# A change to a kernel

A Trainium2 kernel in Tile. Each change is traced through the code before it is run; then its result is given, and at the end why.

## The reference

~~~python
import math
import jax, jax.numpy as jnp
from jax import lax
import numpy as np
D_MODEL = 1024
BATCH = 1
SEQ = 2048
DEPTH = 1
D_MIX = D_MODEL
MLA_HEADS = 8
MLA_NOPE = 64
MLA_ROPE = 32
MLA_V = 64
MLA_WIDTH = MLA_HEADS * MLA_V
Q_LORA = 256
KV_LORA = 128
ROPE_THETA = 10000.0
Q_BLOCK = 128
CHUNK = 128
G_HEADS = 8
G_WIDTH = D_MIX - MLA_WIDTH
G_HEAD_DIM = G_WIDTH // G_HEADS
D_IN = Q_LORA + KV_LORA + MLA_ROPE + MLA_WIDTH + 3 * G_WIDTH
DN_ALPHA = (2.0 * DEPTH) ** 0.25
DN_BETA = (8.0 * DEPTH) ** -0.25
EPS = 1e-5
kernel_name = "hybrid_mla_gmlp_parallel_deepnorm"
def _rmsnorm(x, g):
    xf = x.astype(jnp.float32)
    y = xf * lax.rsqrt(jnp.mean(xf * xf, axis=-1, keepdims=True) + EPS)
    return (y * g.astype(jnp.float32)).astype(x.dtype)
def _layernorm(x, g, b):
    xf = x.astype(jnp.float32)
    mu = jnp.mean(xf, axis=-1, keepdims=True)
    var = jnp.mean(jnp.square(xf - mu), axis=-1, keepdims=True)
    y = (xf - mu) * lax.rsqrt(var + EPS)
    return (y * g.astype(jnp.float32) + b.astype(jnp.float32)).astype(x.dtype)
def _rope(t, positions):
    half = MLA_ROPE // 2
    inv_freq = 1.0 / (ROPE_THETA ** (jnp.arange(half, dtype=jnp.float32) / half))
    ang = positions.astype(jnp.float32)[..., None] * inv_freq
    cos = jnp.cos(ang)[:, :, None, :].astype(t.dtype)
    sin = jnp.sin(ang)[:, :, None, :].astype(t.dtype)
    t1, t2 = t[..., :half], t[..., half:]
    return jnp.concatenate([t1 * cos - t2 * sin, t1 * sin + t2 * cos], axis=-1)
def _causal_attention(q, k, v):
    b, s, h, dqk = q.shape
    dv = v.shape[-1]
    nb = s // Q_BLOCK
    scale = 1.0 / math.sqrt(dqk)
    qb = q.reshape(b, nb, Q_BLOCK, h, dqk).transpose(1, 0, 2, 3, 4)
    kpos = jnp.arange(s)
    def one_block(args):
        qi, i = args
        sc = jnp.einsum('bqhd,bkhd->bhqk', qi, k).astype(jnp.float32) * scale
        qpos = i * Q_BLOCK + jnp.arange(Q_BLOCK)
        mask = kpos[None, :] <= qpos[:, None]
        sc = jnp.where(mask[None, None], sc, -jnp.inf)
        p = jax.nn.softmax(sc, axis=-1).astype(v.dtype)
        return jnp.einsum('bhqk,bkhd->bqhd', p, v)
    o = lax.map(one_block, (qb, jnp.arange(nb)))
    return o.transpose(1, 0, 2, 3, 4).reshape(b, s, h, dv)
def setup_inputs(seed: int = 0) -> dict:
    key = jax.random.key(seed)
    ks = jax.random.split(key, 16)
    f32 = jnp.float32
    x = jax.random.normal(ks[0], (BATCH, SEQ, D_MODEL), f32)
    positions = jnp.broadcast_to(jnp.arange(SEQ, dtype=jnp.int32)[None, :], (BATCH, SEQ))
    w_in = jax.random.normal(ks[1], (D_MODEL, D_IN), f32) * D_MODEL ** -0.5
    q_norm_g = 1.0 + 0.02 * jax.random.normal(ks[2], (Q_LORA,), f32)
    w_uq = jax.random.normal(ks[3], (Q_LORA, MLA_HEADS * (MLA_NOPE + MLA_ROPE)), f32) * Q_LORA ** -0.5
    kv_norm_g = 1.0 + 0.02 * jax.random.normal(ks[4], (KV_LORA,), f32)
    w_ukv = jax.random.normal(ks[5], (KV_LORA, MLA_HEADS * (MLA_NOPE + MLA_V)), f32) * KV_LORA ** -0.5
    sgu_norm_g = 1.0 + 0.02 * jax.random.normal(ks[6], (G_WIDTH,), f32)
    sgu_norm_b = 0.02 * jax.random.normal(ks[7], (G_WIDTH,), f32)
    w_spatial = jax.random.normal(ks[8], (G_HEADS, CHUNK, CHUNK), f32) * CHUNK ** -0.5
    b_spatial = 1.0 + 0.02 * jax.random.normal(ks[9], (G_HEADS, CHUNK), f32)
    w_out = jax.random.normal(ks[10], (D_MIX, D_MODEL), f32) * (D_MIX ** -0.5) * DN_BETA
    ln_g = 1.0 + 0.02 * jax.random.normal(ks[11], (D_MODEL,), f32)
    ln_b = 0.02 * jax.random.normal(ks[12], (D_MODEL,), f32)
    return {"x": x, "positions": positions, "w_in": w_in, "q_norm_g": q_norm_g,
            "w_uq": w_uq, "kv_norm_g": kv_norm_g, "w_ukv": w_ukv,
            "sgu_norm_g": sgu_norm_g, "sgu_norm_b": sgu_norm_b,
            "w_spatial": w_spatial, "b_spatial": b_spatial, "w_out": w_out,
            "ln_g": ln_g, "ln_b": ln_b}
def _hybrid_mixer(h, positions, w_in, q_norm_g, w_uq, kv_norm_g, w_ukv,
                  sgu_norm_g, sgu_norm_b, w_spatial, b_spatial, w_out):
    b, s, _ = h.shape
    proj = jnp.einsum('bsd,de->bse', h, w_in)
    splits = np.cumsum([Q_LORA, KV_LORA, MLA_ROPE, MLA_WIDTH, G_WIDTH, G_WIDTH]).tolist()
    c_q, c_kv, k_rope, z_a, u, v = jnp.split(proj, splits, axis=-1)[:6]
    z_b = proj[..., splits[-1]:]
    q = jnp.einsum('bsr,re->bse', _rmsnorm(c_q, q_norm_g), w_uq)
    q = q.reshape(b, s, MLA_HEADS, MLA_NOPE + MLA_ROPE)
    q_nope, q_rope = q[..., :MLA_NOPE], _rope(q[..., MLA_NOPE:], positions)
    kv = jnp.einsum('bsr,re->bse', _rmsnorm(c_kv, kv_norm_g), w_ukv)
    kv = kv.reshape(b, s, MLA_HEADS, MLA_NOPE + MLA_V)
    k_nope, val = kv[..., :MLA_NOPE], kv[..., MLA_NOPE:]
    k_r = jnp.broadcast_to(_rope(k_rope[:, :, None, :], positions), (b, s, MLA_HEADS, MLA_ROPE))
    qf = jnp.concatenate([q_nope, q_rope], axis=-1)
    kf = jnp.concatenate([k_nope, k_r], axis=-1)
    attn = _causal_attention(qf, kf, val).reshape(b, s, MLA_WIDTH)
    out_a = attn * jax.nn.silu(z_a)
    u = jax.nn.gelu(u, approximate=False)
    v = _layernorm(jax.nn.gelu(v, approximate=False), sgu_norm_g, sgu_norm_b)
    nc = s // CHUNK
    vc = v.reshape(b, nc, CHUNK, G_HEADS, G_HEAD_DIM)
    causal = jnp.tril(jnp.ones((CHUNK, CHUNK), dtype=bool))
    w_s = jnp.where(causal[None], w_spatial, 0.0).astype(v.dtype)
    sv = jnp.einsum('hts,bcshd->bcthd', w_s, vc) + b_spatial.T[None, None, :, :, None]
    sgu = u * sv.reshape(b, s, G_WIDTH)
    out_b = sgu * jax.nn.silu(z_b)
    merged = jnp.concatenate([out_a, out_b], axis=-1)
    return jnp.einsum('bse,ed->bsd', merged, w_out)
def reference(x, positions, w_in, q_norm_g, w_uq, kv_norm_g, w_ukv,
              sgu_norm_g, sgu_norm_b, w_spatial, b_spatial, w_out, ln_g, ln_b):
    h = x
    for _ in range(DEPTH):
        y = _hybrid_mixer(h, positions, w_in, q_norm_g, w_uq, kv_norm_g, w_ukv,
                          sgu_norm_g, sgu_norm_b, w_spatial, b_spatial, w_out)
        h = _layernorm(DN_ALPHA * h + y, ln_g, ln_b)
    return h
_first_inputs = setup_inputs
def setup_inputs(seed=0):
    import zlib
    import numpy as np
    out = dict(_first_inputs(seed))
    spreads = {}
    factors = {'q_norm_g': 8.0,
     'w_uq': 2.752,
     'kv_norm_g': 8.0,
     'sgu_norm_g': 8.0,
     'sgu_norm_b': 8.0,
     'b_spatial': 8.0,
     'ln_g': 2.828,
     'ln_b': 2.887}
    for name, (base, spread) in spreads.items():
        noise = np.random.default_rng([zlib.crc32(name.encode()), seed]).standard_normal(out[name].shape)
        drawn = base * np.exp(spread * noise) if base else spread * noise
        out[name] = __import__('jax').numpy.asarray(drawn.astype(out[name].dtype))
    for name, factor in factors.items():
        out[name] = (out[name] * factor).astype(out[name].dtype)
    return out
_narrow_inputs = setup_inputs
def setup_inputs(seed=0):
    out = dict(_narrow_inputs(seed))
    wider = {'sgu_norm_g': 9.92, 'sgu_norm_b': 9.84, 'b_spatial': 7.05, 'ln_g': 3.18, 'ln_b': 3.18}
    for name, times in wider.items():
        mean = out[name].mean()
        out[name] = (mean + times * (out[name] - mean)).astype(out[name].dtype)
    return out
_drawn_inputs = setup_inputs
def setup_inputs(seed=0):
    import zlib
    import numpy as np
    out = dict(_drawn_inputs(seed))
    spreads = {}
    factors = {}
    for name, (base, spread) in spreads.items():
        noise = np.random.default_rng([zlib.crc32(name.encode()), seed]).standard_normal(out[name].shape)
        drawn = base * np.exp(spread * noise) if base else spread * noise
        out[name] = __import__('jax').numpy.asarray(drawn.astype(out[name].dtype))
    for name, factor in factors.items():
        out[name] = (out[name] * factor).astype(out[name].dtype)
    return out
~~~

## The kernel

This version passes the check below. Parts that the changes do not touch are left out, as marked.

~~~python
import math
from contextlib import ExitStack
import concourse.bass as bass
import concourse.tile as tile
from concourse import bass_utils, mybir
from concourse.masks import make_identity
from concourse._compat import with_exitstack
F32 = mybir.dt.float32
F32R = mybir.dt.float32r
BF16 = mybir.dt.bfloat16
I32 = mybir.dt.int32
AF = mybir.ActivationFunctionType
ALU = mybir.AluOpType
AX = mybir.AxisListType
P = 128
S = 2048
D = 1024
KT = D // P
H = 8
NOPE, ROPE, DV = 64, 32, 64
DQK = NOPE + ROPE
QL, KVL = 256, 128
GW = 512
NB = S // P
NT = S // 512
EPS = 1e-5
ALPHA = 2.0 ** 0.25
SCALE = 1.0 / math.sqrt(DQK)
NEG = -1e30
# ... lines 30 to 35 left out
def _inv_two_pi_parts(n):
    from fractions import Fraction
    rest = Fraction(15915494309189533576888376337251436203445964574046, 10 ** 50)
    parts = []
    for _ in range(n):
        e = math.floor(math.log2(float(rest)))
        q = Fraction(2) ** (e - 10)
        k = int(rest / q)
        parts.append(float(k * q))
        rest -= k * q
    return parts
@with_exitstack
def hybrid_layer_kernel(ctx: ExitStack, tc: tile.TileContext, xT, x, pos, w_feat, w_v, w_c,
                        w_uq, w_uk, w_uv, g_c, sgu_g, sgu_b, w_spT, b_sp,
                        w_out, ln_g, ln_b, out):
# ... lines 51 to 62 stand in the diff
    ps_b = ctx.enter_context(tc.tile_pool(name="ps_b", bufs=2, space=PSUM))
    ps_c = ctx.enter_context(tc.tile_pool(name="ps_c", bufs=2, space=PSUM))
# ... lines 65 to 74 stand in the diff
        eng.tensor_tensor(out=out_, in0=a, in1=b, op=ALU.subtract)
    def bank_a():
        return ps_a.tile([P, 512], F32, name="bank_a")
    def bank_b():
        return ps_b.tile([P, 512], F32, name="bank_b")
    def bank_c():
        return ps_c.tile([P, 512], F32, name="bank_c")
    def rsqrt(y, v, t):
        yi, ti = y.bitcast(I32), t.bitcast(I32)
        dve.tensor_scalar(out=ti, in0=v.bitcast(I32), scalar1=1, scalar2=None,
                          op0=ALU.logical_shift_right)
        dve.tensor_scalar(out=yi, in0=ti, scalar1=-1.0, scalar2=float(0x5F3759DF),
                          op0=ALU.mult, op1=ALU.add)
        for _ in range(3):
            dve.tensor_tensor(out=t, in0=y, in1=y, op=ALU.mult)
            dve.scalar_tensor_tensor(out=t, in0=t, scalar=-0.5, in1=v, op0=ALU.mult, op1=ALU.mult)
# ... lines 91 to 97 stand in the diff
    sin_t = sb.tile([P, NB, 16], F32, name="sin_t")
    ring = sb.tile([P, 6 * 2048], F32R, name="ring")
    xbuf = sb.tile([P, 4 * 4096], F32R, name="xbuf")
    def area16(shape, dt, name):
        return sb.tile(shape, dt, name=name, tag="area16")
    def area12(shape, name):
        return sb.tile(shape, F32R, name=name, tag="area12")
    def raw2k(shape):
        return sb.tile(shape, F32, name="raw", tag="raw", bufs=5)
    def consts_early():
        make_identity(nc, ident)
# ... lines 109 to 115 stand in the diff
                           compare_op=ALU.is_ge, fill=NEG, base=0, channel_multiplier=1)
        pool.memset(f(zo[:, 0:64]), 0.0)
        pool.memset(f(zo[:, 64:128]), 1.0)
        pool.memset(f(zo[:, 128:192]), 0.0)
    pools = {}
    att = {"ph": [xbuf[:, 10240 + i * 512:10752 + i * 512] for i in range(4)]}
    def t2_tile(shape, dt, name, bufs):
        return pools["t2"].tile(shape, dt, name=name, tag=name, bufs=bufs)
    def load_kv_w():
        wkv = att["wkv"] = area12([P, 2, 2, 512], "wkv")
        for i, src in enumerate((w_uk, w_uv)):
            raw = raw2k([P, 512])
            sp.dma_start(out=raw, in_=src)
            act.copy(out=wkv[:, i, 0], in_=raw)
            sub(dve, wkv[:, i, 1], raw, f(wkv[:, i, 0]))
    kt = [ring[0:DQK + 1, i * 4096:(i + 1) * 4096].rearrange("p (c s) -> p c s", c=2) for i in range(3)]
    q1 = xbuf[0:DQK + 1, 12288:16384].rearrange("p (c s) -> p c s", c=2)
    zo_ = [zo[:, 0:128], zo[:, 64:192]]
    def qs_(h):
# ... lines 135 to 142 stand in the diff
        for c in range(2):
            sp.dma_start(out=f(kt[i][NOPE:DQK, c, :]), in_=kr_d[c])
        pool.memset(f(kt[i][DQK:DQK + 1, 0, :]), 1.0)
    def v_init(b):
        pool.memset(f(vt[:, b, :, 128:192]), 1.0)
    def k_unit(pr_, st):
        ss = slice(st * 512, (st + 1) * 512)
        cs = slice(pr_ * P, (pr_ + 1) * P)
        xps = bank_c()
        for i, (w, c) in enumerate(((0, 0), (1, 0), (0, 1))):
            pe.matmul(xps, att["wkv"][:, 0, w, cs], ckv[:, c, ss], start=(i == 0), stop=(i == 2))
        for e in range(2):
            k_ = kslot(2 * pr_ + e)
            rows = slice(64 * e, 64 * e + 64)
            act.copy(out=k_[0:64, 0, ss], in_=xps[rows])
            sub(dve, k_[0:64, 1, ss], xps[rows], f(k_[0:64, 0, ss]))
    def v_unit(g, b):
        bs = slice(b * P, (b + 1) * P)
        cs = slice(g * 256, (g + 1) * 256)
        xps = bank_c()
        for i, (c, w) in enumerate(((0, 0), (0, 1), (1, 0))):
            pe.matmul(xps[:, :256], ckv[:, c, bs], att["wkv"][:, 1, w, cs], start=(i == 0), stop=(i == 2))
        src = xps[:, 0:256].rearrange("p (g e d) -> p g e d", g=2, d=64)
        hi = vt[:, b, :, 64:320].rearrange("p g (e d) -> p g e d", e=2)[:, :, :, 0:64]
# ... lines 167 to 175 stand in the diff
        bounds = list(range(0, end, 512))
        if len(bounds) > 1 and end - bounds[-1] < 256:
            bounds[-1] -= 128
        return [(lo, bounds[c + 1] if c + 1 < len(bounds) else max(end, 256)) for c, lo in enumerate(bounds)]
    def max_unit(h, qb, c):
        if h not in mx:
            mx[h] = sb.tile([P, NB, 4], F32, name="mxt", tag="mxt", bufs=2)
            pool.memset(mx[h], NEG)
        q_, k_ = qs_(h), kslot(h)
        end = (qb + 1) * P
        ch = max_chunks(qb)
        lo, hi = ch[c]
        last = c + 1 == len(ch)
        xps = bank_c()
# ... lines 190 to 198 stand in the diff
        mm_ = sb.tile([P, NB], F32, name="mrow", tag="mrow", bufs=2)
        dve.tensor_reduce(out=mm_[:, 0:n], in_=mx[h][:, b0:b0 + n], axis=AX.X, op=ALU.max)
        xps = bank_c()
        pe.transpose(xps[0:n, 0:P], mm_[:, 0:n], ident)
        ms = sb.tile([NB, P], F32R, name="mst", tag="mst", bufs=2)
        act.mul(out=ms[0:n], in_=xps[0:n, 0:P], mul=-1.0)
        sp.dma_start(out=f(qs_(h)[DQK:DQK + 1, 0, b0 * P:(b0 + n) * P]), in_=f(ms[0:n]))
    def max_units(h, qt):
        u = [(lambda qb=qb, c=c: max_unit(h, qb, c)) for qb in range(4 * qt, 4 * qt + 4)
             for c in range(len(max_chunks(qb)))]
        return u + [lambda: m_finish(h, qt)]
    def prep(h):
        u = [lambda: q_load(h)]
        if h % 2 == 0:
            u += [(lambda st=st: k_unit(h // 2, st)) for st in range(NT)]
        for qt in range(NT):
            u += max_units(h, qt)
        return u
    def v_units(g):
        return [(lambda b=b: v_unit(g, b)) for b in range(NB)]
    pair = {}
    def finish(h, qt, a_ps, b_ps):
        pr_, e = divmod(h, 2)
        own, oth = slice(64 * e, 64 * e + 64), slice(64 - 64 * e, 128 - 64 * e)
        ts = slice(qt * 512, (qt + 1) * 512)
        if e == 0:
            pair[qt] = t2_tile([P, 512], F32, "opair", 4)
        o_ = pair[qt]
        bsb = t2_tile([P, 512], F32, "bsb", 2)
        act.copy(out=o_[own], in_=a_ps[oth])
        act.copy(out=bsb, in_=b_ps)
# ... lines 230 to 237 stand in the diff
            zt = raw2k([P, 512])
            sp.dma_start(out=zt, in_=za_d[pr_, :, ts])
            rb = t2_tile([P, 512], F32, "rb", 2)
            for i in range(2):
                sp.dma_start(out=rb[64 * i:64 * i + 64], in_=r_d[h - 1 + i, qt:qt + 1, :].broadcast_to([64, 512]))
# ... lines 243 to 248 stand in the diff
        units = []
# ... lines 250 to 286 stand in the diff
                        st_['acc'] = t2_tile([P, 512], F32, "acc", 2)
# ... lines 288 to 315 stand in the diff
                    units[i - SKEW][2](units[i - SKEW][1])
            seq.append(u)
        return seq
    with ExitStack() as ph1:
        c1 = ph1.enter_context(tc.tile_pool(name="c1", bufs=1))
        tp = ph1.enter_context(tc.tile_pool(name="tp", bufs=1))
        wr = ring.rearrange("p (s c k n) -> p s c k n", s=6, c=2, k=KT)
        wr_h, wr_l = wr[:, :, 0], wr[:, :, 1]
        xv = xbuf.rearrange("p (t c k n) -> p t c k n", t=2, c=2, k=KT)
        def tmp(shape, dt=F32, name="tmp"):
            return tp.tile(shape, dt, name=name, tag="tmp2k", bufs=12)
        def small(shape, name, bufs=3):
            return tp.tile(shape, F32, name=name, tag=name, bufs=bufs)
        def load_w(slot, src):
            for q in range(2):
                ks = slice(4 * q, 4 * q + 4)
                raw = raw2k([P, 4, P])
# ... lines 333 to 335 left out
        def load_wide(k, src, n, eng):
            raw = raw2k([P, 4, n])
# ... lines 338 to 340 left out
        def load_x(st, k):
            t = st % 2
            raw = raw2k([P, 512])
# ... lines 344 to 358 left out
        def load_spatial():
            wsp = area12([P, 2, H, P], "wsp")
            for hh in range(2):
                hs = slice(4 * hh, 4 * hh + 4)
                raw = raw2k([P, 4, P])
# ... lines 364 to 370 left out
        def load_uq():
            uq = area12([P, 2, 2, 768], "uq")
            for k in range(2):
                for c0, n in ((0, 512), (512, 256)):
                    raw = raw2k([P, n])
# ... lines 376 to 422 left out
        def tok_mm(dst, st, j, n, cols, ks=range(KT)):
# ... lines 424 to 439 left out
        def sgu_norm(gv):
# ... lines 441 to 444 left out
            sm = small([P, 3], "sm")
# ... lines 446 to 456 left out
        def sgu_mix(vh, vl, wsp, gate, ts):
            for half in range(2):
                sg = bank_b().rearrange("p (a b) -> p a b", a=2)
                for a2 in range(2):
                    pr_ = 2 * half + a2
                    cs = slice(pr_ * P, (pr_ + 1) * P)
# ... lines 463 to 465 left out
                for e in range(2):
                    rows = slice(64 * e, 64 * e + 64)
                    dve.tensor_tensor(out=gate[rows, 2 * half:2 * half + 2, ts], in0=sg[rows, :, e * P:(e + 1) * P],
                                      in1=bsp_bc[rows, 2 * half:2 * half + 2], op=ALU.add)
        def c_norm(mm, b):
            st6 = small([P, 2, 6], "cst6")
            mv = small([P, 2, 2], "cmv")
            sm = small([P, 3, 2], "csm")
# ... lines 474 to 489 left out
            for i, (a, c) in enumerate(((t1, co), (t2, si), (t1, si), (t2, co))):
                dve.tensor_tensor(out=rt[:, i, :], in0=a, in1=c, op=ALU.mult)
            sub(dve, cn[:, 384:400], rt[:, 0, :], rt[:, 1, :])
            dve.tensor_tensor(out=cn[:, 400:416], in0=rt[:, 2, :], in1=rt[:, 3, :], op=ALU.add)
            return cn
        def c_turn(cn, b, cq):
            tt = bank_c().rearrange("p (a b) -> p a b", a=4)
            for i in range(3):
                pe.transpose(tt[:, i, :], cn[:, i * P:(i + 1) * P], ident)
            pe.transpose(tt[0:32, 3, :], cn[:, 384:416], ident)
            js = slice((b % 4) * P, (b % 4 + 1) * P)
            bs = slice(b * P, (b + 1) * P)
            act.copy(out=cq[:, 0, :, js], in_=tt[:, 0:2, :])
            sub(dve, cq[:, 1, :, js], tt[:, 0:2, :], f(cq[:, 0, :, js]))
            act.copy(out=ckv[:, 0, bs], in_=tt[:, 2, :])
            sub(dve, ckv[:, 1, bs], tt[:, 2, :], f(ckv[:, 0, bs]))
            krs = tp.tile([32, 2, P], F32R, name="krs", tag="krs", bufs=2)
# ... lines 507 to 520 stand in the diff
            for k in range(2):
                for i, (a, w) in enumerate(((0, 0), (0, 1), (1, 0))):
                    pe.matmul(mm[:, :256], cq[:, a, k, js], uq[:, w, k, 512:768],
                              start=(k == 0 and i == 0), stop=(k == 1 and i == 2))
            qv = mm[:, 0:256].rearrange("p (h r) -> p h r", r=32)
            rt = tmp([P, 4, 8, 16], name="qrt")
            qr = tmp([P, 8, 32], name="qr")
            co = cos_t[:, b:b + 1, :].broadcast_to([P, 8, 16])
            si = sin_t[:, b:b + 1, :].broadcast_to([P, 8, 16])
            t1, t2 = qv[:, :, 0:16], qv[:, :, 16:32]
            for i, (a, c) in enumerate(((t1, co), (t2, si), (t1, si), (t2, co))):
                dve.tensor_tensor(out=rt[:, i], in0=a, in1=c, op=ALU.mult)
            sub(pool, qr[:, :, 0:16], rt[:, 0], rt[:, 1])
            pool.tensor_tensor(out=qr[:, :, 16:32], in0=rt[:, 2], in1=rt[:, 3], op=ALU.add)
            return qr.rearrange("p h r -> p (h r)")
        def q_nope(cq, uq, pr_, ss):
            mm = bank_a()
            cs = slice(pr_ * P, (pr_ + 1) * P)
            for k in range(2):
# ... lines 540 to 546 stand in the diff
            units = []
            def rope_mm(j):
                qr[j] = q_rope_mm(cq, uq, 4 * st + j)
            def rope_turn(g):
# ... lines 551 to 557 stand in the diff
            for g in range(2):
                units.append(lambda g=g: rope_turn(g))
            return units
        def feat_act(c, mm):
            tt = tmp([P, 512], name="act_t")
            act.activation(out=tt, in_=mm, func=AF.Gelu if 4 <= c < 8 else AF.Silu)
            return tt
        def feat_out(c, st, tt, gate):
            ss = slice(st * 512, (st + 1) * 512)
            if c < 8:
                gg = gate[:, c % 4, (st % 2) * 512:(st % 2 + 1) * 512]
                if c < 4:
                    pool.tensor_tensor(out=gg, in0=gg, in1=tt, op=ALU.mult)
                else:
                    pool.tensor_tensor(out=tt, in0=gg, in1=tt, op=ALU.mult)
                    sp.dma_start(out=ob_d[c % 4, :, ss], in_=tt)
            else:
                sp.dma_start(out=za_d[c - 8, :, ss], in_=tt)
        def feat(c, st, slot, gate=None):
            mm = bank_a()
# ... lines 578 to 580 left out
        for hf in range(2):
# ... lines 582 to 595 left out
            if hf == 0:
                first = [bank_a() for _ in range(4)]
# ... lines 598 to 600 left out
                first = [sgu_act(mm) for mm in first]
            gvs, vs, late = {}, {}, []
            def v_step(t):
                if t < 8:
                    if hf == 0 and t < 4:
                        pass
                    else:
                        mm = bank_a()
# ... lines 609 to 618 left out
            for c in range(8):
                if c < 7:
                    load_w(ring_a[c + 1], w_feat[c + 1])
                for s2 in range(2):
                    st = 2 * hf + s2
                    mm = bank_a()
                    feat_mm(mm, st, ring_a[c])
                    tt = feat_act(c, mm)
# ... lines 627 to 646 left out
            fill = []
            def c_step(t):
                if t < 8:
                    mm = bank_a()
# ... lines 651 to 665 left out
            za = [(8, 0), (8, 1), (9, 0), (9, 1), (10, 0), (11, 0), (10, 1), (11, 1)]
            for i, (c, s2) in enumerate(za):
                feat(c, 2 * hf + s2, 4 + c % 2)
                if i < CLAG:
                    c_step(8 + i)
                if i in (1, 3):
                    load_w(4 + (i // 2) % 2, w_feat[10 + i // 2])
                run(10)
                if hf == 0 and i in (5, 7):
                    for k in range(KT):
                        load_x(2 + i // 6, k)
                        if i == 5:
# ... lines 678 to 684 stand in the diff
                    if i == 5:
                        for b in range(NB - 4):
                            v_init(b)
                            fill.insert(4 * b, lambda b=b: v_unit(0, b))
                    if i == 7:
                        run(100)
                        k_init(2)
# ... lines 692 to 784 stand in the diff
    a = {k: np.asarray(v) for k, v in inputs.items()}
    x = a["x"][0]
    w_in = a["w_in"]
    wt = w_in.reshape(KT, P, -1).transpose(1, 0, 2)
    o = np.cumsum([0, QL, KVL, ROPE, 512, 512, 512, 512])
    za, u, v, zb = (wt[:, :, o[i]:o[i + 1]] for i in (3, 4, 5, 6))
    def chunks(w, n):
        return w.reshape(P, KT, -1, n).transpose(2, 0, 1, 3)
    w_feat = np.concatenate([chunks(zb, P), chunks(u, P), chunks(za, P)], 0)
    uq = a["w_uq"].reshape(2, P, H, DQK).transpose(1, 0, 2, 3)
    ukv = a["w_ukv"].reshape(P, H, NOPE + DV)
# ... lines 796 to 815 left out
def kernel(**inputs):
# ... lines 817 to 823 left out
    for name, a in _arrange(inputs).items():
# ... lines 825 to 828 left out
        args.append(nc.dram_tensor(f"in_{name}_dram", a.shape, _mybir.dt.from_np(a.dtype), kind="ExternalInput").ap())
    for i, (shape, dtype) in enumerate(_OUTS):
        dt = _mybir.dt.from_np(_np.dtype(dtype))
        args.append(nc.dram_tensor(f"out_{i}_dram", shape, dt, kind="ExternalOutput").ap())
# ... lines 833 to 837 left out
~~~

## The check

Each version is built for the chip and then run in the instruction-level simulator with its race detector on. The run must end, and the outputs must be finite and agree with the reference within bounds. A version can fail by a data race, a semaphore race, a deadlock, NaN or inf, wrong values, a read of memory that it has not written, or a refusal by the build. The simulator fills memory that was never written with NaN and refuses most reads of bytes that still belong to an earlier tile. Tile gives a tile its slot at its first write; tiles of one tag take their slots in the order in which the code first writes them, while other ready work may be reordered; a deadlock over slots is found when the kernel is built.

## Change 1, to the kernel above

~~~diff
--- before.py
+++ after.py
@@ -51,12 +51,24 @@
     nc = tc.nc
     act, dve, pool, pe, sp = nc.scalar, nc.vector, nc.gpsimd, nc.tensor, nc.sync
     PSUM = bass.MemoryType.PSUM
-    def pool_low(j, nblk):
-        return False
-    def pooled(j, nblk):
-        return j < nblk - 4
+    def block_order(qt):
+        diag, off = [4 * qt, 4 * qt + 1, 4 * qt + 2], list(range(4 * qt))
+        if not MERGE:
+            diag += [4 * qt + 3]
+        if SPREAD == 2 and off:
+            return off[0:1] + diag + off[1:]
+        if not SPREAD or not off:
+            return off + diag
+        n, out_ = len(off) // len(diag), []
+        for i in range(len(diag)):
+            out_ += off[i * n:(i + 1) * n] if i < len(diag) - 1 else off[i * n:]
+            out_.append(diag[i])
+        return out_
     SLAG, VLAG, CLAG = 2, 3, 2
     SKEW = 3
+    YSTART = 3
+    SPREAD, MERGE = 0, 1
+    DEFER = 6
     sb = ctx.enter_context(tc.tile_pool(name="sb", bufs=1))
     dram = ctx.enter_context(tc.tile_pool(name="dram", bufs=1, space=bass.MemoryType.DRAM))
     ps_a = ctx.enter_context(tc.tile_pool(name="ps_a", bufs=4, space=PSUM))
@@ -65,10 +77,12 @@
     za_d = dram.tile([4, P, S], F32, name="za_d")
     ob_d = dram.tile([4, P, S], F32, name="ob_d")
     oa_d = dram.tile([4, P, S], F32, name="oa_d")
-    q_d = dram.tile([2, H, DQK, S], F32, name="q_d")
+    qn_d = dram.tile([2, 4, P, S], F32, name="qn_d")
+    qr_d = dram.tile([2, 2, P, S], F32, name="qr_d")
     kr_d = dram.tile([2, ROPE, S], F32, name="kr_d")
     l_d = dram.tile([H, NT, 512], F32, name="l_d")
     r_d = dram.tile([H, NT, 512], F32, name="r_d")
+    h_d = dram.tile([4, P, D], F32, name="h_d")
     def f(ap):
         return ap.bitcast(F32)
     def sub(eng, out_, a, b):
@@ -91,7 +105,7 @@
             dve.scalar_tensor_tensor(out=y, in0=t, scalar=1.5, in1=y, op0=ALU.add, op1=ALU.mult)
     ident = sb.tile([P, P], F32, name="ident")
     ident16 = sb.tile([P, P], BF16, name="ident16")
-    mask16 = sb.tile([P, 4, P], BF16, name="mask16")
+    mask16 = sb.tile([P, 3, P], BF16, name="mask16")
     zo = sb.tile([P, 192], F32R, name="zo")
     ckv = sb.tile([P, 2, S], F32R, name="ckv")
     cos_t = sb.tile([P, NB, 16], F32, name="cos_t")
@@ -109,7 +123,6 @@
         make_identity(nc, ident16)
         pool.memset(mask16, 0.0)
         pool.memset(mask16[:, 0, :], NEG)
-        pool.memset(mask16[:, 3, :], NEG)
         pool.affine_select(out=mask16[:, 1, :], in_=mask16[:, 1, :], pattern=[[1, P]],
                            compare_op=ALU.is_ge, fill=NEG, base=0, channel_multiplier=-1)
         pool.affine_select(out=mask16[:, 2, :], in_=mask16[:, 2, :], pattern=[[-1, P]],
@@ -135,8 +148,8 @@
         return q1 if h % 2 else att["q0"][0:DQK + 1]
     def q_alloc():
         att["q0"] = area16([P, 2, S], F32R, "q0")
-    vt = xbuf[:, 0:NB * 640].rearrange("p (b g n) -> p b g n", b=NB, g=2)
-    vt5 = xbuf[:, 0:NB * 640].rearrange("p (b g c d) -> p b g c d", b=NB, g=2, d=64)
+    vt = xbuf[:, 0:NB * 640].rearrange("p (g b n) -> p b g n", b=NB, g=2)
+    vt5 = xbuf[:, 0:NB * 640].rearrange("p (g b c d) -> p b g c d", b=NB, g=2, d=64)
     def kslot(h):
         return kt[h % 3]
     def k_init(i):
@@ -167,9 +180,10 @@
         lo = vt5[:, b, :, 0:5:4, :]
         act.copy(out=hi, in_=src)
         sub(dve, lo, src, f(hi))
-    def q_load(h):
-        for c in range(2):
-            sp.dma_start(out=f(qs_(h)[0:DQK, c, :]), in_=q_d[c, h])
+    def q_load(h, cols=slice(0, S)):
+        qn, qr = 64 * (h % 2), 32 * (h % 4)
+        for rows, src in ((slice(0, NOPE), qn_d[:, h // 2, qn:qn + 64]), (slice(NOPE, DQK), qr_d[:, h // 4, qr:qr + 32])):
+            sp.dma_start(out=f(qs_(h)[rows, :, cols]), in_=src.rearrange("c p s -> p c s")[:, :, cols])
     mx = {}
     def max_chunks(qb):
         end = (qb + 1) * P
@@ -190,9 +204,8 @@
         pe.matmul(xps[:, :hi - lo], q_[0:DQK, 0, qb * P:end], k_[0:DQK, 0, lo:hi], start=True, stop=not last)
         if last:
             m0 = end - P - lo
-            w_ = hi - (end - P)
-            pe.matmul(xps[:, m0:m0 + w_], ident16, mask16[:, 2:2 + w_ // P, :], start=False, stop=True)
-        dve.tensor_reduce(out=mx[h][:, qb, c:c + 1], in_=xps[:, :hi - lo], axis=AX.X, op=ALU.max)
+            pe.matmul(xps[:, m0:m0 + P], ident16, mask16[:, 2, :], start=False, stop=True)
+        dve.tensor_reduce(out=mx[h][:, qb, c:c + 1], in_=xps[:, :min(hi, end) - lo], axis=AX.X, op=ALU.max)
     def m_finish(h, qt=None):
         n = NB if qt is None else 4
         b0 = 0 if qt is None else 4 * qt
@@ -230,8 +243,18 @@
         sp.dma_start(out=l_d[h, qt:qt + 1, :], in_=bsb[64 - 64 * e:65 - 64 * e, :])
         dve.tensor_tensor(out=o_[own], in0=a_ps[own], in1=o_[own], op=ALU.add)
         pool.tensor_tensor(out=o_[own], in0=o_[own], in1=bsb[own], op=ALU.add)
+        return lambda acc: finish2(h, qt, o_, acc)
+    def finish2(h, qt, o_, acc):
+        pr_, e = divmod(h, 2)
+        ts = slice(qt * 512, (qt + 1) * 512)
         lc = sb.tile([P, 2, 4], F32, name="lc", tag="lc", bufs=3)
         sp.dma_start(out=lc[:, 0], in_=l_d[h, qt].rearrange("(p c) -> p c", c=4))
+        if acc is not None:
+            aps = bank_c()
+            ac = acc.rearrange("p (q c) -> p c q", c=4)
+            for c in range(4):
+                pe.matmul(aps[:, c:c + 1], ac[:, c], f(zo[:, 64:65]), start=True, stop=True)
+            dve.tensor_tensor(out=lc[:, 0], in0=lc[:, 0], in1=aps[:, 0:4], op=ALU.add)
         dve.reciprocal(lc[:, 1], lc[:, 0])
         sp.dma_start(out=r_d[h, qt].rearrange("(p c) -> p c", c=4), in_=lc[:, 1])
         if e == 1:
@@ -243,6 +266,12 @@
             pool.tensor_tensor(out=o_, in0=o_, in1=rb, op=ALU.mult)
             pool.tensor_tensor(out=o_, in0=o_, in1=zt, op=ALU.mult)
             sp.dma_start(out=oa_d[pr_, :, ts], in_=o_)
+    deferred = []
+    def tick():
+        for d in deferred:
+            d[0] -= 1
+        while deferred and deferred[0][0] <= 0:
+            deferred.pop(0)[1]()
     def main_units(h):
         q_, k_ = qs_(h), kslot(h)
         e, g = h % 2, (h % 4) // 2
@@ -250,37 +279,36 @@
         for qt in range(NT):
             nblk = 4 * qt + 4
             st_ = {}
-            def score(j, qt=qt, st_=st_, nblk=nblk):
+            def scores(j, o_, c0, w, qt=qt):
+                qs = slice(qt * 512 + c0, qt * 512 + c0 + w)
+                js = slice(j * P, (j + 1) * P)
                 d = j - 4 * qt
-                c0 = 0 if d <= 0 else (128 * d if d < 3 else 256)
-                qs = slice(qt * 512 + c0, (qt + 1) * 512)
-                js = slice(j * P, (j + 1) * P)
-                sps = bank_a()
-                o_ = sps[:, c0:512]
                 pe.matmul(o_, k_[0:DQK + 1, 0, js], q_[0:DQK + 1, 0, qs], start=True, stop=False)
                 pe.matmul(o_, k_[0:DQK, 1, js], q_[0:DQK, 0, qs], start=False, stop=False)
                 pe.matmul(o_, k_[0:DQK, 0, js], q_[0:DQK, 1, qs], start=False, stop=(d < 0))
                 if d >= 0:
-                    if d < 3:
-                        pe.matmul(sps[:, c0:c0 + P], ident16, mask16[:, 1, :], start=False, stop=True)
-                    else:
-                        pe.matmul(sps[:, 256:512], ident16, mask16[:, 0:2, :], start=False, stop=True)
+                    m = mask16[:, 1, :] if d < 3 else mask16[:, 0:2, :]
+                    pe.matmul(o_[:, 0:P if d < 3 else 2 * P], ident16, m, start=False, stop=True)
+            def score(j, qt=qt, st_=st_, scores=scores):
+                d = j - 4 * qt
+                c0 = max(0, P * min(d, 2)) if d < 2 or not MERGE else 0
+                sps = bank_a()
+                o_ = sps[:, c0:512]
+                if d < 2 or not MERGE:
+                    scores(j, o_, c0, 512 - c0)
+                else:
+                    scores(j, sps[:, 0:256], 256, 256)
+                    scores(j + 1, sps[:, 256:512], 256, 256)
                 n_ = att["n"] = att.get("n", -1) + 1
                 if n_ < 2:
                     att["ph"].append(t2_tile([P, 512], F32R, f"ph{n_}", 1))
                 ph = att["ph"][n_ % 6]
                 pl = t2_tile([P, 512], F32R, "pl", 5)
-                if pool_low(j, nblk):
-                    pf = raw2k([P, 512])
-                    act.activation(out=pf, in_=o_, func=AF.Exp, scale=SCALE)
-                    act.copy(out=ph, in_=pf)
-                    sub(pool, pl, pf, f(ph))
-                else:
-                    act.activation(out=o_, in_=o_, func=AF.Exp, scale=SCALE)
-                    act.copy(out=ph[:, c0:512], in_=o_)
-                    sub(dve, pl[:, c0:512], o_, f(ph[:, c0:512]))
-                st_[j] = (ph, pl, c0)
-                if pooled(j, nblk):
+                act.activation(out=o_, in_=o_, func=AF.Exp, scale=SCALE)
+                act.copy(out=ph[:, c0:512], in_=o_)
+                sub(dve, pl[:, c0:512], o_, f(ph[:, c0:512]))
+                st_[j] = (ph, pl)
+                if d < 0:
                     if 'p0' not in st_:
                         st_['p0'] = ph
                     elif 'acc' not in st_:
@@ -288,28 +316,36 @@
                         pool.tensor_tensor(out=st_['acc'], in0=f(st_['p0']), in1=f(ph), op=ALU.add)
                     else:
                         pool.tensor_tensor(out=st_['acc'], in0=st_['acc'], in1=f(ph), op=ALU.add)
-            def pv(j, qt=qt, st_=st_, nblk=nblk):
-                if j == 0:
+            def pv(j, qt=qt, st_=st_):
+                d = j - 4 * qt
+                if 'a' not in st_:
                     st_['a'], st_['b'] = bank_b(), bank_b()
+                    st_['left'] = 4 * qt + 4
                 a_ps, b_ps = st_['a'], st_['b']
-                ph, pl, c0 = st_.pop(j)
-                v_ = vt[:, j, g]
-                cs = slice(c0, 512)
-                last = j == nblk - 1
-                va, vb = (v_[:, 0:128], v_[:, 64:192]) if e == 0 else (v_[:, 192:320], v_[:, 128:256])
-                pe.matmul(a_ps[:, cs], va, ph[:, cs], start=(j == 0), stop=last)
-                pe.matmul(b_ps[:, cs], vb, pl[:, cs], start=(j == 0), stop=False)
-                if j == 4 * qt and j > 0:
-                    pe.matmul(b_ps, f(zo_[e]), st_['acc'], start=False, stop=False)
-                if not pooled(j, nblk):
-                    pe.matmul(b_ps[:, cs], zo_[e], ph[:, cs], start=False, stop=last)
+                ph, pl = st_.pop(j)
+                if d < 2 or not MERGE:
+                    c0 = max(0, P * min(d, 2))
+                    parts = [(j, slice(c0, 512), slice(c0, 512))]
+                else:
+                    parts = [(j + i, slice(256, 512), slice(256 * i, 256 * i + 256)) for i in range(2)]
+                for jj, cs, ps in parts:
+                    v_ = vt[:, jj, g]
+                    first, last = st_['left'] == 4 * qt + 4, st_['left'] == 1
+                    st_['left'] -= 1
+                    va, vb = (v_[:, 0:128], v_[:, 64:192]) if e == 0 else (v_[:, 192:320], v_[:, 128:256])
+                    pe.matmul(a_ps[:, cs], va, ph[:, ps], start=first, stop=last)
+                    pe.matmul(b_ps[:, cs], vb, pl[:, ps], start=first, stop=last and d < 0)
+                    if d >= 0:
+                        pe.matmul(b_ps[:, cs], zo_[e], ph[:, ps], start=False, stop=last)
                 if last:
-                    finish(h, qt, a_ps, b_ps)
-            for j in range(nblk):
-                units.append((score, j, pv))
+                    rest = finish(h, qt, a_ps, b_ps)
+                    deferred.append([DEFER, lambda: rest(st_.get('acc'))])
+            order = block_order(qt)
+            units += [(score, j, pv) for j in order]
         seq = []
         for i in range(len(units) + SKEW):
             def u(i=i):
+                tick()
                 if i < len(units):
                     units[i][0](units[i][1])
                 if i >= SKEW:
@@ -507,14 +543,13 @@
             act.copy(out=krs[:, 0, :], in_=tt[0:32, 3, :])
             sub(dve, krs[:, 1, :], tt[0:32, 3, :], f(krs[:, 0, :]))
             sp.dma_start(out=kr_d[:, :, bs].rearrange("t r s -> r t s"), in_=f(krs))
-        def q_out(src_ps, h0, hn, rows, r0, ss):
+        def q_out(src_ps, dst):
             qh = tmp([P, 512], F32R, name="qh")
             ql = tmp([P, 512], F32R, name="ql")
             act.copy(out=qh, in_=src_ps)
             sub(dve, ql, src_ps, f(qh))
             for i, qq in enumerate((qh, ql)):
-                for n_ in range(hn):
-                    sp.dma_start(out=q_d[i, h0 + n_, r0:r0 + rows, ss], in_=f(qq[n_ * rows:(n_ + 1) * rows]))
+                sp.dma_start(out=dst[i], in_=f(qq))
         def q_rope_mm(cq, uq, b):
             js = slice((b % 4) * P, (b % 4 + 1) * P)
             mm = bank_a()
@@ -540,7 +575,7 @@
                 for i, (w, a) in enumerate(((0, 0), (1, 0), (0, 1))):
                     pe.matmul(mm, uq[:, w, k, cs], cq[:, a, k, :],
                               start=(k == 0 and i == 0), stop=(k == 1 and i == 2))
-            q_out(mm, 2 * pr_, 2, 64, 0, ss)
+            q_out(mm, qn_d[:, pr_, :, ss])
         def q_units(st, cq, uq):
             ss = slice(st * 512, (st + 1) * 512)
             qr = {}
@@ -551,7 +586,7 @@
                 tt = bank_c()
                 for j in range(4):
                     pe.transpose(tt[:, j * P:(j + 1) * P], qr[j][:, g * P:(g + 1) * P], ident)
-                q_out(tt, 4 * g, 4, 32, NOPE, ss)
+                q_out(tt, qr_d[:, g, :, ss])
             for j in range(4):
                 units.append(lambda j=j: rope_mm(j))
                 units.append(lambda j=j: q_nope(cq, uq, j, ss))
@@ -678,7 +713,8 @@
                             load_wide(k, w_v, P, pool)
                 if hf == 1:
                     if i == CLAG - 1:
-                        fill.extend([load_kv_w, q_alloc, lambda: k_init(0), lambda: k_init(1), lambda: q_load(0)])
+                        fill.extend([load_kv_w, q_alloc, lambda: k_init(0), lambda: k_init(1)])
+                        fill.extend([(lambda st=st: q_load(0, slice(st * 512, (st + 1) * 512))) for st in range(NT)])
                         fill.extend([(lambda st=st: k_unit(0, st)) for st in range(NT)])
                         for qt in range(4):
                             fill.extend(max_units(0, qt))
@@ -692,93 +728,129 @@
                         for b in range(NB - 4, NB):
                             v_init(b)
                             v_unit(0, b)
+    def out_alloc():
+        att["oa12"] = area12([P, 6, 512], "oa12")
+    def wo16_alloc():
+        att["wo16"] = area16([P, 2, 2, D], F32R, "wo16")
+    def wo(k, c):
+        if k in (2, 3):
+            return att["wo16"][:, k - 2, c]
+        if k in (6, 7):
+            return ckv[:, k - 6, c * 1024:(c + 1) * 1024]
+        i = {4: 4, 5: 5, 0: 0, 1: 1}[k]
+        return ring[:, i * 2048 + c * 1024:i * 2048 + (c + 1) * 1024]
+    def load_wo(k):
+        for n in range(2):
+            ns = slice(n * 512, (n + 1) * 512)
+            raw = raw2k([P, 512])
+            sp.dma_start(out=raw, in_=w_out[k * P:(k + 1) * P, ns])
+            act.copy(out=wo(k, 0)[:, ns], in_=raw)
+            sub(dve, wo(k, 1)[:, ns], raw, f(wo(k, 0)[:, ns]))
+    def mo(st, k, c):
+        i = 2 * k + c
+        if st == 2:
+            return xbuf[:, 5120 + i * 512:5632 + i * 512]
+        return xbuf[:, i * 512:i * 512 + 512] if i < 10 else att["oa12"][:, i - 10]
+    def load_m(st, k):
+        raw = raw2k([P, 512])
+        src = oa_d if k < 4 else ob_d
+        sp.dma_start(out=raw, in_=src[k % 4, :, st * 512:(st + 1) * 512])
+        act.copy(out=mo(st, k, 0), in_=raw)
+        sub(dve, mo(st, k, 1), raw, f(mo(st, k, 0)))
+    KORD = [4, 5, 6, 7, 0, 1, 2, 3]
+    ST6 = sb.tile([P, 4, 2, 6], F32, name="ST6")
+    def y_mm(y, st, j, ns, ks):
+        js = slice(j * P, (j + 1) * P)
+        for k in ks:
+            for i, (a, w) in enumerate(((0, 0), (0, 1), (1, 0))):
+                pe.matmul(y, mo(st, k, a)[:, js], wo(k, w)[:, ns],
+                          start=(k == KORD[0] and i == 0), stop=(k == KORD[-1] and i == 2))
+    def y_early_units(j, n):
+        ns = slice(n * 512, (n + 1) * 512)
+        st_ = {}
+        def part(i):
+            if i == 0:
+                st_["y"] = bank_c()
+                st_["x"] = raw2k([P, 512])
+                sp.dma_start(out=st_["x"], in_=x[j * P:(j + 1) * P, ns])
+            y_mm(st_["y"], 0, j, ns, KORD[2 * i:2 * i + 2])
+            if i == 3:
+                xr = st_["x"]
+                dve.scalar_tensor_tensor(out=xr, in0=xr, scalar=ALPHA, in1=st_["y"], op0=ALU.mult, op1=ALU.add)
+                dve.bn_stats(out=ST6[:, j, n, :], in_=xr)
+                sp.dma_start(out=h_d[j, :, ns], in_=xr)
+        return [(lambda i=i: part(i)) for i in range(4)]
     with ExitStack() as ph2:
         pools["t2"] = ph2.enter_context(tc.tile_pool(name="t2", bufs=1))
         for h in range(H):
             mu = main_units(h)
             pre = prep(h + 1) if h + 1 < H else []
+            first = 0
+            if h == 7:
+                pre = [out_alloc, wo16_alloc]
+                for k in KORD:
+                    pre += [lambda k=k: load_wo(k), lambda k=k: load_m(0, k)]
+                for j in range(4):
+                    for n in range(2):
+                        pre += y_early_units(j, n)
+                first = YSTART
             done = 0
             for i, u in enumerate(mu):
                 u()
-                want = (i + 1) * len(pre) // len(mu)
+                want = max(0, i + 1 - first) * len(pre) // (len(mu) - first)
                 while done < want:
                     pre[done]()
                     done += 1
+            if h == H - 1:
+                while deferred:
+                    tick()
             if h == 3:
                 for u in v_units(1):
                     u()
     with ExitStack() as ph3:
         t3 = ph3.enter_context(tc.tile_pool(name="t3", bufs=1))
-        wo16 = area16([P, 2, 2, D], F32R, "wo16")
-        def wo(k, c):
-            if k in (0, 1):
-                return wo16[:, k, c]
-            i = {4: 0, 5: 1, 6: 4, 7: 5, 2: 2, 3: 3}[k]
-            return ring[:, i * 2048 + c * 1024:i * 2048 + (c + 1) * 1024]
         lg_bc = t3.tile([P, D], F32, name="lg_bc")
         lb_bc = t3.tile([P, D], F32, name="lb_bc")
-        def load_wo(k):
+        sp.dma_start(out=lg_bc, in_=ln_g.rearrange("(o n) -> o n", o=1).broadcast_to([P, D]))
+        sp.dma_start(out=lb_bc, in_=ln_b.rearrange("(o n) -> o n", o=1).broadcast_to([P, D]))
+        def norm(b, hh, st6):
+            mv = t3.tile([P, 2], F32, name="mv", tag="mv", bufs=2)
+            dve.bn_aggr(out=mv, in_=st6.rearrange("p a b -> p (a b)"))
+            sm = t3.tile([P, 3], F32, name="sm", tag="sm", bufs=2)
+            dve.tensor_scalar(out=sm[:, 0:1], in0=mv[:, 1:2], scalar1=EPS, scalar2=None, op0=ALU.add)
+            rsqrt(sm[:, 1:2], sm[:, 0:1], sm[:, 2:3])
             for n in range(2):
                 ns = slice(n * 512, (n + 1) * 512)
-                raw = raw2k([P, 512])
-                sp.dma_start(out=raw, in_=w_out[k * P:(k + 1) * P, ns])
-                act.copy(out=wo(k, 0)[:, ns], in_=raw)
-                sub(pool if n else dve, wo(k, 1)[:, ns], raw, f(wo(k, 0)[:, ns]))
-        def mo(st, k, c):
-            if st == 0 and k < 3:
-                return oa12[:, k, c]
-            if st == 0 and k == 3:
-                return xbuf[:, 10240 + c * 512:10752 + c * 512]
-            if st > 0:
-                o = ((st + 1) % 2) * 8192 + c * 4096 + k * 512
-                return xbuf[:, o:o + 512]
-            return ckv[:, c, (k - 4) * 512:(k - 3) * 512]
-        def load_m(st, k):
-            raw = raw2k([P, 512])
-            src = oa_d if k < 4 else ob_d
-            sp.dma_start(out=raw, in_=src[k % 4, :, st * 512:(st + 1) * 512])
-            act.copy(out=mo(st, k, 0), in_=raw)
-            sub(dve, mo(st, k, 1), raw, f(mo(st, k, 0)))
-        order = [4, 5, 6, 7, 0, 1, 2, 3]
-        oa12 = area12([P, 3, 2, 512], "oa12")
-        for k in order:
-            load_wo(k)
-            load_m(0, k)
-        sp.dma_start(out=lg_bc, in_=ln_g.rearrange("(o n) -> o n", o=1).broadcast_to([P, D]))
-        sp.dma_start(out=lb_bc, in_=ln_b.rearrange("(o n) -> o n", o=1).broadcast_to([P, D]))
-        for st in range(NT):
+                dve.scalar_tensor_tensor(out=hh[:, ns], in0=hh[:, ns], scalar=mv[:, 0:1], in1=lg_bc[:, ns],
+                                         op0=ALU.subtract, op1=ALU.mult)
+                dve.scalar_tensor_tensor(out=hh[:, ns], in0=hh[:, ns], scalar=sm[:, 1:2], in1=lb_bc[:, ns],
+                                         op0=ALU.mult, op1=ALU.add)
+                sp.dma_start(out=out[b * P:(b + 1) * P, ns], in_=hh[:, ns])
+        for k in KORD:
+            load_m(1, k)
+        for st in range(1, NT):
             if st + 1 < NT:
-                for k in order:
+                for k in KORD:
                     load_m(st + 1, k)
             for j in range(4):
                 b = st * 4 + j
-                js = slice(j * P, (j + 1) * P)
                 xr = t3.tile([P, D], F32, name="xr", tag="xr", bufs=2)
                 sp.dma_start(out=xr, in_=x[b * P:(b + 1) * P, :])
-                hh = t3.tile([P, D], F32, name="hh", tag="hh", bufs=2)
+                hh = t3.tile([P, D], F32, name="hh", tag="hh", bufs=3)
                 st6 = t3.tile([P, 2, 6], F32, name="st6", tag="st6", bufs=2)
                 for n in range(2):
                     ns = slice(n * 512, (n + 1) * 512)
                     y = bank_a()
-                    for k in order:
-                        for i, (a, w) in enumerate(((0, 0), (0, 1), (1, 0))):
-                            pe.matmul(y, mo(st, k, a)[:, js], wo(k, w)[:, ns],
-                                      start=(k == order[0] and i == 0), stop=(k == order[-1] and i == 2))
+                    y_mm(y, st, j, ns, KORD)
                     dve.scalar_tensor_tensor(out=hh[:, ns], in0=xr[:, ns], scalar=ALPHA, in1=y,
                                              op0=ALU.mult, op1=ALU.add)
                     dve.bn_stats(out=st6[:, n, :], in_=hh[:, ns])
-                mv = t3.tile([P, 2], F32, name="mv", tag="mv", bufs=2)
-                dve.bn_aggr(out=mv, in_=st6.rearrange("p a b -> p (a b)"))
-                sm = t3.tile([P, 3], F32, name="sm", tag="sm", bufs=2)
-                dve.tensor_scalar(out=sm[:, 0:1], in0=mv[:, 1:2], scalar1=EPS, scalar2=None, op0=ALU.add)
-                rsqrt(sm[:, 1:2], sm[:, 0:1], sm[:, 2:3])
-                for n in range(2):
-                    ns = slice(n * 512, (n + 1) * 512)
-                    dve.scalar_tensor_tensor(out=hh[:, ns], in0=hh[:, ns], scalar=mv[:, 0:1], in1=lg_bc[:, ns],
-                                             op0=ALU.subtract, op1=ALU.mult)
-                    dve.scalar_tensor_tensor(out=hh[:, ns], in0=hh[:, ns], scalar=sm[:, 1:2], in1=lb_bc[:, ns],
-                                             op0=ALU.mult, op1=ALU.add)
-                    sp.dma_start(out=out[b * P:(b + 1) * P, ns], in_=hh[:, ns])
+                norm(b, hh, st6)
+                if j % 2 and st < 3:
+                    b_ = 2 * (st - 1) + j // 2
+                    hh = t3.tile([P, D], F32, name="hh", tag="hh", bufs=3)
+                    sp.dma_start(out=hh, in_=h_d[b_])
+                    norm(b_, hh, ST6[:, b_])
 _OUTS = [((S, D), 'float32')]
 def _arrange(inputs):
     import numpy as np
~~~

### Trace

1. Hunks in order:
   - `block_order`, MERGE, SPREAD, YSTART and DEFER are added; `pooled` and `pool_low` go.
   - DRAM: `q_d` becomes `qn_d` and `qr_d`; `h_d` is new.
   - `mask16` shrinks from 4 to 3 blocks.
   - `vt`/`vt5` over `xbuf[:, 0:10240]` change from (b g n) to (g b n).
   - `q_load` takes columns; `max_unit` masks one block and reduces only to `end`.
   - `finish` splits; `finish2` is deferred by ticks, with a `bank_c` for the acc column sums.
   - `score`/`pv` merge blocks d=2 and d=3 into one bank.
   - `q_out` writes whole 128-row tiles.
   - `q_load(0)` becomes four fill entries.
   - The output weights, st=0 operands and st=0 output product move into head 7; `ST6` and `hh` bufs=3 are new.

2. Block order. With MERGE=1 and SPREAD=0, qt=0 gives [0,1,2] and qt=1 gives [0..3,4,5,6]. Units per head are 3+7+11+15=36, and `mu` has 39 entries. `left` starts at 4qt+4: 4qt off blocks, two diagonals, and two in the merged unit, so `last` is met on part j+1. `first` always falls on a d≤0 block covering all 512 columns. Closed.

3. Merged scores. `scores(j, sps[:, 0:256], 256, 256)` runs three matmuls plus the mask, then `scores(j + 1, sps[:, 256:512], 256, 256)` starts. The second start clears bits over the whole bank; does that spoil the first half? The Trainium skill's PSUM page says that `first_mm` clears bits and not data, and the first group is already complete. Masks: d=2 uses the triangle on its first 128 columns; d=3 uses NEG then the triangle over 256 columns. `pv` reads `ph[:, 0:256]` and `ph[:, 256:512]` into output columns 256:512. Correct.

4. Denominator. Off blocks no longer add to `b_ps`; `finish2` forms `ac[:, c]`, columns 4q+c of acc, against the ones column `zo[:, 64:65]`. `aps[q,c]` is then the sum for query 4q+c, the layout of `lc[:, 0]` read as "(p c) -> p c". Both matmul operands are F32, and VectorE adds one SBUF and one PSUM input. For qt=0 acc is None and is skipped. Closed.

5. Deferral. qt=0's last pv is in u(5); the counter 6 reaches 0 at the tick of u(11). Does `load_m(0, 3)` in head 7 read `oa_d[3]` columns 0:512 before `finish2(7,0)`? `pre` has 2+16+32=50 entries; `load_m(0,3)` is index 17, needing (i-2)*50//36 ≥ 18, so i=15. The write comes at i=11. The other `oa_d` rows belong to heads 0 to 5. The final flush `while deferred: tick()` precedes the reads of st 1 to 3. Closed.

6. Slots. A y part holds one of two `bank_c` banks over four units; a `finish2` between them takes the other and does not depend on y finishing. `st_["x"]` holds one of five raw slots. `opair` has 4 slots; the next even head's first tile needs the slot from `finish2(odd,0)`, emitted long before. acc has 2 slots with at most two live. `oa12` is 6*512*4=12288 bytes, the same as uq's 2*2*768*4. `wo16` and `q0` are 16384 bytes each, and q0's last reader is head 6. No cycle appears.

7. Head 7 overlays. `kslot(7)` is ring 4096:8192. `wo` for k=0,1 uses 0:4096 and for k=4,5 uses 8192:12288; neither is live. ckv's last reader is `k_unit` for pair 3, emitted by `prep(6)`. `mo(0,...)` uses xbuf 0:5120, which in the new layout is vt's g=0 half; head 7 has g=(7%4)//2=1, at 5120:10240. That is the purpose of the layout change. Closed for phase 2.

8. The same layout in phase 1. `xv = xbuf.rearrange("p (t c k n) -> p t c k n", t=2, ...)` puts t=0 at 0:8192 and t=1 at 8192:16384, and `load_x` uses `t = st % 2`. The unchanged code at hf=1, i=5 runs `for b in range(NB - 4): v_init(b)`, that is b=0..11. Which half of xbuf does that touch?
   - Old layout: block b is b*640 to b*640+640, so b=11 ends at 7680, below 8192. Only t=0 (st=2) was overwritten.
   - The `za` order ends s2=0 at i=5 with (11,0), so st=2 was then finished.
   - New layout: `v_init` writes `vt[:, b, :, 128:192]` for g=0 at b*320+128 and g=1 at 5120+b*320+128.
   - b=0: 128:192 and 5248:5312. b=9: g=1 at 8128:8192, the last that fits. b=10: g=1 at 8448:8512. b=11: 8768:8832.
   The last two lie in t=1.

9. Is t=1 still needed? The remaining entries are `(10, 1), (11, 1)` at i=6 and 7, calling `feat(c, 2 * hf + s2, ...)` with st=3, so t=1. The body of `feat_mm` is left out, but x for st=3 is loaded with t=1, and the boundary NB-4 fits that use. Offset 8448 is t=1, c=0 (high part), k=0, n=256:320; offset 8768 is k=1, n=64:128. The memset writes 1.0 into 128 partitions of 64 token columns in each.

10. Does anything reload or order it away? `v_init` is called directly in the i=5 branch, before the i=6 `feat`. Tile keeps program order for these conflicting accesses: the memset waits for earlier reads, and the later matmuls wait for the memset. It is therefore no data race; the later matmuls read 1.0 in place of x. No x load for st=3 is shown after i=5. `v_unit(0, b)` for b=9, 10 and 11, if `run(10)` reaches them before i=7, would also put v values at 8000:8320, 8320:8640 and 8640:8960. b=9 then also crosses 8192.

11. Size of the error. Chunks 10 and 11 are `za_d[2]` and `za_d[3]`, the gates of heads 4 to 7. For 128 tokens of st=3 a 128-long slice of the 1024-long dot product uses 1.0 instead of a unit normal: the gate input moves by about sqrt(2*128/1024)=0.5. Silu of it multiplies attention outputs whose values carry `kv_norm_g` near 8. That is far above the precision which the hi/lo split products aim for. Everything stays finite: the bytes are written, typed F32R, and belong to the same tile `xbuf`, so neither the stale-tile nor the unwritten-byte check applies.

12. Other places. `q_out` writes row 64*(h%2) of pair h//2 and row 32*(h%4) of group h//4, matching `q_load`. `max_unit` masks 128 columns from m0 and stops the reduction at min(hi, end). `norm` for the early blocks takes b_=0..3 over st=1,2 with `ST6[:, b_]` and `h_d[b_]` written in head 7. t3 grows by one 4 KiB `hh`, while t2 is closed by then.

13. Weighing: no build fault or deadlock was found in the printed lines. The certain fault is the reuse of x for st=3 by `v_init(10)` and `v_init(11)` under the new (g b n) layout, ordered by Tile, so it occurs on every schedule and ends in finite wrong output in the last 512 tokens. The remaining doubt is the unseen body of `feat_mm` and the width of the bounds. Forecast: wrong values.

Verdict before the run: it gives wrong values (chance of passing: 7 in 100).

### Result

The version gave wrong values.

~~~text
output 0 (1, 2048, 1024): relative error 6.277e-02 (under 2e-2 is asked for); farthest at (0, 1820, 966): -0.17082379758358002 for -4.001924514770508
~~~

## Trying a fix

Steps 8 to 10 found it: token 1820 of `(0, 1820, 966)` is column 284 of st=3, inside the n=256:320 that `v_init(10)` overwrites. The early set must end at b=8, because `v_unit(0, 9)` also crosses 8192; b=9 to 15 must wait for i=7.

~~~diff
--- before.py
+++ after.py
@@ -720,5 +720,5 @@
                             fill.extend(max_units(0, qt))
                     if i == 5:
-                        for b in range(NB - 4):
+                        for b in range(NB - 7):
                             v_init(b)
                             fill.insert(4 * b, lambda b=b: v_unit(0, b))
@@ -726,5 +726,5 @@
                         run(100)
                         k_init(2)
-                        for b in range(NB - 4, NB):
+                        for b in range(NB - 7, NB):
                             v_init(b)
                             v_unit(0, b)
~~~

Early block 8 ends at 5120+9*320=8000, below 8192, so x of st=3 stays whole through `(11, 1)`. The late loop covers b=9 to 15, so all 16 blocks are written once and head 0 finds them. No tile or slot is added; three calls of `v_unit` move behind `run(100)`. A smaller numerical fault hidden by this one remains possible, but the failing token matches exactly, and steps 3 to 7 hold. Chance of passing: 93 in 100.

The patched version passed the check.

The pass confirms that x of st=3 has to outlive the last two `feat` calls. It does not show that "must end at b=8" holds: `v_init(9)` fits, and moving block 9 rests on when the left-out `run` reaches `v_unit(0, 9)`. "steps 3 to 7 hold" is false for step 4. The patch cures the fault, keeps the new layout and gives up early fill for three blocks. The patched version was not run on a chip.

## Why change 1 failed

The rule comes from the code: two views of one tile overlap, and a write placed earlier in program order destroys data that a later read needs. Before the change, block 11 ended at 7680, below 8192, and that protected t=1 under the bound `NB - 4`. No checker rule is involved, so a chip would store the same ones and give wrong output (not run).

The trace in hindsight. The forecast was right, by the true cause. Steps 8 and 9 decided it: `v_init` offsets against t=1 at 8192, with two `feat` calls still to come.

Step 4 is false where it says "Off blocks no longer add to `b_ps`": `pe.matmul(b_ps[:, cs], vb, pl[:, ps], start=first, stop=last and d < 0)` still runs for them; only the column sum of `acc` moved to `finish2`.

Step 10's `v_unit` overlap for b=9 to 11 rested on the left-out body of `run`, and step 9's use of t=1 on the left-out `feat_mm`. The failing token and the pass of the patched version support the second; no run tested the first alone.

To carry over. When a view over a shared buffer is relaid, recompute the extent of each index still written while another view of that buffer is being read; a loop bound such as `range(NB - 4)` may have been fitted to the old layout.
